# A change to a kernel

A Trainium2 kernel in Tile for eight cores. Each change is traced through the code before it is run; then its result is given, and at the end why.

## The inputs

From the reference program:

~~~python
D_MODEL = 1024
BATCH = 1
SEQ = 2048
DEPTH = 1
D_MIX = D_MODEL
HEAD_DIM = 64
N_Q_HEADS = 8
N_KV_HEADS = 2
Q_PER_KV = N_Q_HEADS // N_KV_HEADS
D_ATTN = N_Q_HEADS * HEAD_DIM
D_CONV = D_MIX - D_ATTN
CONV_WIDTH = 31
WINDOW = 128
BLOCK = 128
N_BUCKETS = 32
MAX_EXACT = N_BUCKETS // 2
MAX_DISTANCE = 128
D_FF = int(math.ceil(8 * D_MODEL / 3 / 256) * 256)
EPS = 1e-6
D_Q = N_Q_HEADS * HEAD_DIM
D_KV = N_KV_HEADS * HEAD_DIM
D_IN = D_Q + 2 * D_KV + 2 * D_CONV
kernel_name = "hymba_conformer_swa_sink_hybrid"
_drawn_inputs = setup_float32
def setup_float32(seed: int = 0) -> dict:
    key = jax.random.key(0)
    ks = jax.random.split(key, 20)
    f = jnp.float32
    nrm = lambda k, shp, sc: jax.random.normal(k, shp, f) * sc
    gain = lambda k, n: 1.0 + 0.05 * jax.random.normal(k, (n,), f)
    return {
        "x": jax.random.normal(ks[0], (BATCH, SEQ, D_MODEL), f),
        "mix_pre_g": gain(ks[1], D_MODEL),
        "mix_post_g": gain(ks[2], D_MODEL),
        "ffn_pre_g": gain(ks[3], D_MODEL),
        "ffn_post_g": gain(ks[4], D_MODEL),
        "w_in": nrm(ks[5], (D_MODEL, D_IN), D_MODEL ** -0.5),
        "conv_dw": nrm(ks[6], (CONV_WIDTH, D_CONV), CONV_WIDTH ** -0.5),
        "conv_dw_b": nrm(ks[7], (D_CONV,), 0.02),
        "conv_ln_g": gain(ks[8], D_CONV),
        "conv_ln_b": nrm(ks[9], (D_CONV,), 0.02),
        "w_conv_pw": nrm(ks[10], (D_CONV, D_CONV), D_CONV ** -0.5),
        "attn_sinks": nrm(ks[11], (N_Q_HEADS,), 0.5),
        "rel_bias": nrm(ks[12], (N_BUCKETS, N_Q_HEADS), 0.5),
        "w_out": nrm(ks[13], (D_MIX, D_MODEL), D_MIX ** -0.5),
        "w_gate": nrm(ks[14], (D_MODEL, D_FF), D_MODEL ** -0.5),
        "w_up": nrm(ks[15], (D_MODEL, D_FF), D_MODEL ** -0.5),
        "w_down": nrm(ks[16], (D_FF, D_MODEL), D_FF ** -0.5),
    }
def setup_float32(seed=0):
    import zlib
    import numpy as np
    out = dict(_drawn_inputs(seed))
    spreads = {}
    factors = {'conv_ln_b': 3.676, 'attn_sinks': 8.0}
    for name, (base, spread) in spreads.items():
        noise = np.random.default_rng([zlib.crc32(name.encode()), seed]).standard_normal(out[name].shape)
        drawn = base * np.exp(spread * noise) if base else spread * noise
        out[name] = __import__('jax').numpy.asarray(drawn.astype(out[name].dtype))
    for name, factor in factors.items():
        out[name] = (out[name] * factor).astype(out[name].dtype)
    return out
def setup_inputs():
    return {k: jnp.asarray(v).astype(jnp.bfloat16) for k, v in setup_float32(0).items()}
~~~

## The kernel

This version passes the check below.

~~~python
import math
import ml_dtypes
import numpy as np
import concourse.bass as bass
from concourse import mybir
from concourse.libnrt import PhysicalAddress, get_dma_mask_from_physical, logical_to_physical_core_id
BF = mybir.dt.bfloat16
F32 = mybir.dt.float32
ACTF = mybir.ActivationFunctionType
ALU = mybir.AluOpType
AX = mybir.AxisListType
ET = mybir.EngineType
P = 128
D = 1024
DFF = 2816
NJ = DFF // P
FA = 1920
EPS = 1e-6
NEG = -1e30
def input_shard_spec():
    return {}
def _bucket(d):
    if d < 16:
        return d
    v = 16 + int(math.log(d / 16) / math.log(128 / 16) * 16)
    return min(v, 31)
def _consts():
    bf = ml_dtypes.bfloat16
    c = np.zeros((P, 352), np.float32)
    c[:, 0:128] = np.eye(P)
    c[:, 128:256] = np.eye(P)[::-1]
    for p in range(P):
        c[p, 256 + p % 32] = 1.0
    for j in range(4):
        for m in range(8):
            c[4 * m + j, 288 + j * 8 + m] = 0.5
    e = np.zeros((33, 384), np.float32)
    for i in range(384):
        d = 255 - i
        if 0 <= d < 128:
            e[_bucket(d), i] = 1.0
        else:
            e[32, i] = 1.0
    f = np.zeros((8, P, 2), np.float32)
    f[1:, :, 0] = 1.0
    f[0, :, 1] = NEG
    return c.astype(bf), e.astype(bf), f
def kernel(tc, ins, outs):
    nc = tc.nc
    with nc.allow_non_contiguous_dma(reason="small parameter vectors"):
        with (
            tc.tile_pool(name="sb", bufs=1) as sb,
            tc.tile_pool(name="wk", bufs=2) as wk,
            tc.tile_pool(name="psum", bufs=1, space=bass.MemoryType.PSUM) as pp,
        ):
            _body(tc, nc, ins, outs[0], sb, wk, pp)
def _body(tc, nc, ins, out, sb, wk, pp):
    x = ins["x"]
    cst_np, e_np, f_np = _consts()
    cst_d = nc.inline_tensor(cst_np, name="cst_d")
    e_d = nc.inline_tensor(e_np, name="e_d")
    f_d = nc.inline_tensor(f_np, name="f_d")
    r_d = nc.dram_tensor("rline", (8, 384), BF)
    pid = nc.sync.partition_id()
    pe, ve, ac, po = nc.tensor, nc.vector, nc.scalar, nc.gpsimd
    def ps(shape, tag, dt=F32):
        return pp.tile(shape, dt, name="ps_" + tag, tag=tag, bufs={"A": 2, "B": 2, "S": 2, "T": 1, "C": 1}[tag])
    def tl(shape, name, dt=BF, tag=None):
        return sb.tile(shape, dt, name=name, tag=tag or name, bufs=1)
    win = tl([P, 8, 1792], "win", tag="big")
    wg = tl([P, 8, FA], "wg", tag="wgt")
    wu = tl([P, 8, FA], "wu")
    ar1 = tl([P, 8192], "ar1", tag="arena1")
    ar2 = tl([P, 8192], "ar2", tag="arena2")
    wo = tl([P, 8, D], "wo", tag="arena3")
    prob = ar1[:, 0:4096].rearrange("p (b h k) -> p b h k", b=2, h=8)
    hb1 = ar1[:, 4096:6144].rearrange("p (h k) -> p h k", h=8)
    hb0 = ar1[:, 6144:7168].rearrange("p (h k) -> p h k", h=8)
    xh = ar1[:, 7168:8192]
    wd = ar2[:, 0:4096].rearrange("p (m c) -> p m c", c=32)
    xT = ar2[:, 4096:7168].rearrange("p (c t) -> p c t", c=8)
    sq = ar2[:, 7168:8192].rearrange("p (c t) -> p c t", c=4)
    ar4 = tl([P, 7424], "ar4", tag="arena4")
    y = ar4[:, 0:1024].rearrange("p (c t) -> p c t", c=4)
    mixT = ar4[:, 1024:3072].rearrange("p (c t) -> p c t", c=8)
    wpw = ar4[:, 3072:5120].rearrange("p (c n) -> p c n", c=4)
    qT = ar4[:, 5120:6144].rearrange("p (g t) -> p g t", g=4)
    abw = ar4[:, 6144:6656].rearrange("p (a t) -> p a t", a=4)
    kT = ar4[:, 6656:7040]
    v = ar4[:, 7040:7424].rearrange("p (t d) -> p t d", t=3)
    ar5 = tl([P, 10496], "ar5", tag="arena5")
    xn2 = ar5[:, 0:2048].rearrange("p (b d) -> p b d", b=2)
    pt2 = ar5[:, 2048:4096].rearrange("p (b d) -> p b d", b=2)
    sh4 = ar5[:, 4096:8704].rearrange("p (b d) -> p b d", b=4)
    th2 = ar5[:, 8704:9280].rearrange("p (b d) -> p b d", b=2)
    hc2 = ar5[:, 9280:9856].rearrange("p (b d) -> p b d", b=2)
    abs_ = ar5[:, 9856:10368].rearrange("p (a t) -> p a t", a=2)
    wsc = ar5[:, 10368:10496]
    cst = tl([P, 352], "cst")
    ident, anti = cst[:, 0:128], cst[:, 128:256]
    xo = tl([P, 2, D], "xo")
    hnT = tl([P, 8, 256], "hnT")
    gpost = tl([P, 2, D], "gpost")
    gpre = tl([P, 2, 8], "gpre")
    nhalf = tl([P, 4], "nhalf", F32)
    ew = ar1[0:33, 512:896]
    rba = tl([33, 8], "rba")
    dwn = ar1[0:32, 896:1408]
    flg = tl([P, 2], "flg", F32)
    cvec = tl([P, 3, 4], "cvec")
    snk = tl([P, 8], "snk")
    rsb = ar1[0:8, 1408:1792]
    win_d = ins["w_in"].rearrange("(p c) n -> p c n", c=8)
    wg_d = ins["w_gate"].rearrange("(p c) n -> p c n", c=8)
    wu_d = ins["w_up"].rearrange("(p c) n -> p c n", c=8)
    order = tc.manual_schedule(engines={ET.PE, ET.SP, ET.DVE, ET.Activation, ET.Pool})
    order.__enter__()
    ac.dma_start(out=rba[0:32, :], in_=ins["rel_bias"][:, :])
    ac.dma_start(out=ew, in_=e_d[:, :])
    ac.dma_start(out=cst[:], in_=cst_d[:, :])
    ac.dma_start(out=gpre[:, 0, :], in_=ins["mix_pre_g"].rearrange("(p c) -> p c", c=8))
    nc.sync.dma_start(out=xo[:, 0, :], in_=x[0, bass.ds(pid * 256, 128), :])
    nc.sync.dma_start(out=xo[:, 1, :], in_=x[0, bass.ds(pid * 256 + 128, 128), :])
    nc.sync.dma_start(out=xh, in_=x[0, bass.ds((pid * 256 + 1920) % 2048, 128), :])
    nc.sync.dma_start(out=win[:, :, 512:768], in_=win_d[:, :, 512:768])
    zer = ar1[:, 0:512]
    ve.memset(zer, 0.0)
    ve.memset(dwn, 0.0)
    ve.memset(rba[32:33, :], NEG)
    ve.memset(nhalf[:], -0.5)
    po.dma_start(out=dwn[1:32, :], in_=ins["conv_dw"][:, :])
    def rstd(dst, s0, s1=None):
        if s1 is None:
            po.tensor_scalar(dst, s0, D * EPS, None, ALU.add)
        else:
            po.tensor_scalar(dst, s1, s0, D * EPS, ALU.add, ALU.add)
        po.tensor_tensor(dst, dst, nhalf[:, 0:1], ALU.pow)
    def warm(n, tag="B"):
        wps = ps([P, 512], tag)
        for _ in range(n):
            src = zer if tag == "B" else gpost[:, 0, 0:512]
            pe.matmul(wps[:], lhsT=src[:, 0:128], rhs=src, start=True, stop=True)
    warm(5)
    rps = ps([8, 384], "C")
    pe.matmul(rps[:], lhsT=rba[:], rhs=ew, start=True, stop=True)
    ve.tensor_copy(rsb, rps[:])
    nc.sync.dma_start(out=r_d[:, :], in_=rsb)
    nc.sync.dma_start(out=flg[:], in_=f_d[bass.ds(pid, 1), :, :].rearrange("a p f -> (a p) f"))
    nc.sync.dma_start(out=win[:, :, 0:512], in_=win_d[:, :, 0:512])
    nc.sync.dma_start(out=hb1, in_=bass.AP(r_d, 0, [[1, P], [384, 8], [1, 256]]))
    for lo in (0, 256):
        for base in (1280, 768):
            nc.sync.dma_start(
                out=win[:, :, base + lo : base + lo + 256], in_=win_d[:, :, base + lo : base + lo + 256]
            )
    po.dma_start(out=snk[:], in_=ins["attn_sinks"][:].unsqueeze(0).to_broadcast([P, 8]))
    for i, n in enumerate(["conv_dw_b", "conv_ln_g", "conv_ln_b"]):
        po.dma_start(out=cvec[:, i, :], in_=ins[n].rearrange("(c p) -> p c", p=P))
    po.dma_start(out=gpre[:, 1, :], in_=ins["ffn_pre_g"].rearrange("(p c) -> p c", c=8))
    nc.sync.dma_start(out=wo[0:64, 0:4, :], in_=ins["w_out"][0:256, :].rearrange("(g p) n -> p g n", p=64))
    nc.sync.dma_start(out=wo[64:128, 0:4, :], in_=ins["w_out"][256:512, :].rearrange("(g p) n -> p g n", p=64))
    nc.sync.dma_start(out=wpw, in_=ins["w_conv_pw"].rearrange("(c p) n -> p c n", p=P))
    nc.sync.dma_start(out=wo[:, 4:8, :], in_=ins["w_out"][512:1024, :].rearrange("(c p) n -> p c n", p=P))
    nc.sync.dma_start(out=gpost[:, 0, :], in_=ins["mix_post_g"][:].unsqueeze(0).to_broadcast([P, D]))
    for a, b in ((0, 640), (640, 1280), (1280, 1920)):
        nc.sync.dma_start(out=wg[:, :, a:b], in_=wg_d[:, :, a:b])
        nc.sync.dma_start(out=wu[:, :, a:b], in_=wu_d[:, :, a:b])
    nc.sync.dma_start(out=gpost[:, 1, :], in_=ins["ffn_post_g"][:].unsqueeze(0).to_broadcast([P, D]))
    warm(2)
    wsp = ps([P, 16, 8], "C")
    for g in range(16):
        for j in range(4):
            pe.matmul(
                wsp[32 * j : 32 * j + 32, g, :],
                lhsT=dwn[:, 32 * g : 32 * g + 32],
                rhs=cst[0:32, 288 + 8 * j : 296 + 8 * j],
                start=True, stop=True,
            )
    gpf = tl([P, 2, 8], "gpf", F32)
    cv = tl([P, 3, 4], "cv", F32)
    cvh = tl([P, 2, 4], "cvh", F32)
    nsnk = tl([P, 8], "nsnk", F32)
    def wd_part(c):
        ve.tensor_tensor(
            wd[:, 32 * c : 32 * c + 32, :],
            wsc[:, 32 * c : 32 * c + 32].unsqueeze(2).to_broadcast([P, 32, 32]),
            cst[:, 256:288].unsqueeze(1).to_broadcast([P, 32, 32]),
            ALU.mult,
        )
    def transpose8(xn, tags):
        tp = [ps([P, n, P], tag, BF) for n, tag in zip((5, 3), tags)]
        xnv = xn.rearrange("t (p c) -> t c p", c=8)
        for c in range(8):
            pe.transpose(tp[c // 5][:, c % 5, :], xnv[:, c, :], ident)
        return tp
    def scale_evac(dst, tp, gi):
        ve.tensor_tensor(
            dst[:, 0:5, :], tp[0][:], gpre[:, gi, 0:5].unsqueeze(2).to_broadcast([P, 5, P]), ALU.mult
        )
        for c in range(5, 8):
            ac.activation(dst[:, c, :], tp[1][:, c - 5, :], ACTF.Copy, scale=gpf[:, gi, c : c + 1])
    ssx = tl([P, 4], "ssx", F32)
    rsx = tl([P, 4], "rsx", F32)
    xsrc = [xh, xo[:, 0, :], xo[:, 1, :]]
    xns, tps = {}, {}
    def x_stat(t):
        junk = wk.tile([P, D], BF, name="junk", bufs=1)
        if t == 1:
            ac.activation(junk[:, 0:576], xsrc[t][:, 0:576], ACTF.Square, accum_out=ssx[:, 1:2])
            jk2 = wk.tile([P, 512], BF, name="tmp")
            ve.scalar_tensor_tensor(
                jk2[:, 0:448], xsrc[t][:, 576:D], 1.0, xsrc[t][:, 576:D], ALU.mult, ALU.mult, accum_out=ssx[:, 3:4]
            )
            rstd(rsx[:, 1:2], ssx[:, 1:2], ssx[:, 3:4])
        else:
            ac.activation(junk[:], xsrc[t], ACTF.Square, accum_out=ssx[:, t : t + 1])
            rstd(rsx[:, t : t + 1], ssx[:, t : t + 1])
    def x_scale(t):
        xns[t] = xn2[:, t // 2, :]
        if t == 0:
            ve.tensor_scalar(xns[t], xsrc[t], rsx[:, 0:1], flg[:, 0:1], ALU.mult, ALU.mult)
        else:
            ve.tensor_scalar(xns[t], xsrc[t], rsx[:, t : t + 1], None, ALU.mult)
    def x_evac(t):
        scale_evac(xT[:, :, t * P : (t + 1) * P], tps[t], 0)
    x_stat(1)
    ve.tensor_scalar(gpre[:, 0, :], gpre[:, 0, :], 32.0, None, ALU.mult)
    ve.tensor_copy(gpf[:, 0, :], gpre[:, 0, :])
    warm(4)
    x_scale(1)
    tps[1] = transpose8(xns[1], "SS")
    x_stat(2)
    x_scale(2)
    tps[2] = transpose8(xns[2], "AB")
    x_stat(0)
    x_evac(1)
    x_scale(0)
    tps[0] = transpose8(xns[0], "AB")
    ac.copy(wsc, wsp[:].rearrange("p a b -> p (a b)"))
    x_evac(2)
    x_evac(0)
    po.tensor_scalar(nsnk[:], snk[:], -1.0, None, ALU.mult)
    po.tensor_copy(cv, cvec[:])
    po.tensor_scalar(cvh[:], cv[:, 1:3, :], 0.5, None, ALU.mult)
    po.tensor_scalar(gpre[:, 1, :], gpre[:, 1, :], 32.0, None, ALU.mult)
    po.tensor_copy(gpf[:, 1, :], gpre[:, 1, :])
    vp = ps([P, 3, P], "B")
    def v_tile(t):
        for c in range(8):
            pe.matmul(
                vp[:, t, :], lhsT=xT[:, c, t * P : (t + 1) * P], rhs=win[:, c, 640:768], start=c == 0, stop=c == 7
            )
    v_tile(1)
    v_tile(2)
    kp = ps([P, 384], "B")
    for c in range(8):
        pe.matmul(kp[:], lhsT=win[:, c, 512:640], rhs=xT[:, c, :], start=c == 0, stop=c == 7)
    v_tile(0)
    ac.copy(kT, kp[:])
    ac.copy(v, vp[:])
    wd_part(0)
    for gp in range(2):
        qp = ps([P, 2, 256], "A")
        for gi in range(2):
            g = gp * 2 + gi
            for c in range(8):
                for a in range(2):
                    pe.matmul(
                        qp[64 * a : 64 * a + 64, gi, :],
                        lhsT=win[:, c, a * 256 + g * 64 : a * 256 + g * 64 + 64],
                        rhs=xT[:, c, 128:384], start=c == 0, stop=c == 7,
                    )
        ac.mul(qT[:, gp * 2 : gp * 2 + 2, :], qp[:], 0.125)
    wd_part(1)
    ve.tensor_scalar(hb0, hb1[:, :, 0:128], flg[:, 1:2], None, ALU.add)
    wd_part(2)
    wd_part(3)
    mx = tl([P, 2, 8], "mx", F32)
    nm = tl([P, 2, 8], "nm", F32)
    sm = tl([P, 2, 8], "sm", F32)
    es = tl([P, 2, 8], "es", F32)
    rd = tl([P, 2, 8], "rd", F32)
    spd = {}
    def s_mm(b, gp, tags="SS"):
        sps = spd[b, gp] = [ps([P, 2, 256], tag) for tag in tags]
        for a in range(2):
            h0 = a * 4 + gp * 2
            if b == 0:
                pe.matmul(sps[a][:, :, 0:128], lhsT=anti, rhs=hb0[:, h0 : h0 + 2, :],
                          start=True, stop=False, skip_group_check=True)
                pe.matmul(sps[a][:, :, 128:256], lhsT=anti, rhs=hb1[:, h0 : h0 + 2, 128:256],
                          start=False, stop=False, skip_group_check=True)
            else:
                pe.matmul(sps[a][:], lhsT=anti, rhs=hb1[:, h0 : h0 + 2, :],
                          start=True, stop=False, skip_group_check=True)
        for gi in range(2):
            for a in range(2):
                pe.matmul(
                    sps[a][:, gi, :],
                    lhsT=qT[64 * a : 64 * a + 64, gp * 2 + gi, b * P : (b + 1) * P],
                    rhs=kT[64 * a : 64 * a + 64, b * P : b * P + 256],
                    start=False, stop=gi == 1, skip_group_check=True,
                )
    def s_max(b, gp, a):
        hs = slice(a * 4 + gp * 2, a * 4 + gp * 2 + 2)
        ve.tensor_reduce(mx[:, b, hs], spd[b, gp][a][:], AX.X, ALU.max)
        ve.scalar_tensor_tensor(nm[:, b, hs], mx[:, b, hs], -1.0, nsnk[:, hs], ALU.mult, ALU.min)
    def s_exp(b, gp, a):
        for gi in range(2):
            h = a * 4 + gp * 2 + gi
            ac.activation(
                prob[:, b, h, :], spd[b, gp][a][:, gi, :], ACTF.Exp,
                bias=nm[:, b, h : h + 1], accum_out=sm[:, b, h : h + 1],
            )
    def norm_sum(b):
        ve.tensor_tensor(es[:, b, :], nm[:, b, :], nsnk[:], ALU.subtract)
        ac.activation(es[:, b, :], es[:, b, :], ACTF.Exp)
        ve.tensor_tensor(sm[:, b, :], sm[:, b, :], es[:, b, :], ALU.add)
        ve.reciprocal(rd[:, b, :], sm[:, b, :])
    def norm_p(b, hs, act=()):
        for h in hs:
            if h in act:
                ac.activation(prob[:, b, h, :], prob[:, b, h, :], ACTF.Copy, scale=rd[:, b, h : h + 1])
                continue
            ve.tensor_scalar(prob[:, b, h, :], prob[:, b, h, :], rd[:, b, h : h + 1], None, ALU.mult)
    yps, glus = {}, {}
    glu_cols = [(96, 160, 0, 157), (253, 131, 157, 128)]
    def glu(c, t):
        x0, n, _, _ = glu_cols[t]
        ap_ = ps([P, n], "A")
        gp_ = ps([P, n], "B")
        for k in range(8):
            pe.matmul(gp_[:], lhsT=win[:, k, 1280 + c * P : 1408 + c * P], rhs=xT[:, k, x0 : x0 + n], start=k == 0, stop=k == 7)
        for k in range(8):
            pe.matmul(ap_[:], lhsT=win[:, k, 768 + c * P : 896 + c * P], rhs=xT[:, k, x0 : x0 + n], start=k == 0, stop=k == 7)
        th = th2[:, c % 2, 0:n]
        ac.activation(th, gp_[:], ACTF.Tanh, scale=0.5)
        glus[c, t] = th, ap_
    def glu_m(c, t):
        n = glu_cols[t][1]
        th, ap_ = glus[c, t]
        ve.scalar_tensor_tensor(hc2[:, c % 2, 0:n], th, 1.0, ap_[:], ALU.add, ALU.mult)
    def glu_sh(c, t):
        _, n, s0, w = glu_cols[t]
        hc = hc2[:, c % 2, 0:n]
        sh = sh4[:, c, :].rearrange("p (g t) -> p g t", g=4)
        for gg in range(4):
            for j in range(4):
                idx = gg * 4 + j
                cp_ = po.tensor_copy if idx % 4 == 2 or (c < 3 and idx in (4, 12)) else ac.copy if idx in (9, 15) else ve.tensor_copy
                cp_(sh[32 * j : 32 * j + 32, gg, s0 : s0 + w], hc[32 * gg : 32 * gg + 32, j : j + w])
    def taps(c, t):
        sh = sh4[:, c, :].rearrange("p (g t) -> p g t", g=4)
        if c == 0:
            yps[t] = ps([P, 4, P], "CT"[t])
        for m in range(8):
            for gg in range(4):
                pe.matmul(
                    yps[t][32 * gg : 32 * gg + 32, c, :],
                    lhsT=wd[:, (4 * c + gg) * 8 + m, :],
                    rhs=sh[:, gg, 1 + 4 * m + t * P : 129 + 4 * m + t * P],
                    start=m == 0, stop=m == 7,
                )
    def taps_y(c, t):
        ac.activation(y[:, c, t * P : (t + 1) * P], yps[t][:, c, :], ACTF.Identity, bias=cv[:, 0, c : c + 1])
    def taps_sq(t, cs):
        ts = slice(t * P, (t + 1) * P)
        ve.tensor_tensor(sq[:, cs, ts], y[:, cs, ts], y[:, cs, ts], ALU.mult)
    ptd = {}
    def trp(b, a, tag):
        tp = ps([P, 2, 4, P], tag, BF)
        for hf in range(2):
            for g in range(4):
                pe.transpose(tp[:, hf, g, :], prob[:, b, a * 4 + g, hf * P : (hf + 1) * P], ident)
        pt = ptd[b, a] = pt2[:, a, :].rearrange("p (f g q) -> p f g q", f=2, g=4)
        (ve.tensor_copy if a and b else ac.copy)(pt, tp[:])
    def pv(b, tag):
        op = ps([P, 4, P], tag)
        for hf in range(2):
            for a in range(2):
                pe.matmul(
                    op[64 * a : 64 * a + 64].rearrange("p g q -> p (g q)"),
                    lhsT=v[:, b + hf, 64 * a : 64 * a + 64],
                    rhs=ptd[b, a][:, hf].rearrange("p g q -> p (g q)"),
                    start=hf == 0, stop=hf == 1,
                )
        ve.tensor_copy(mixT[:, 0:4, b * P : (b + 1) * P], op[:])
    mps = {}
    def wout_half(t, ks, ns=(0, 1)):
        if t not in mps:
            mps[t] = [ps([P, 512], "AB"[n]) for n in range(2)]
        for n in ns:
            for k in ks:
                pe.matmul(
                    mps[t][n][:], lhsT=mixT[:, k, t * P : (t + 1) * P], rhs=wo[:, k, n * 512 : (n + 1) * 512],
                    start=k == 0, stop=k == 7,
                )
    onec = tl([P, 1], "onec")
    ve.memset(onec[:], 1.0 / 512)
    abb, stp, abp = {}, {}, {}
    def ln_stats(t):
        stp[t] = ps([P, 2], "C")
        for i, src in enumerate((y, sq)):
            for c in range(4):
                pe.matmul(
                    stp[t][:, i : i + 1], lhsT=src[:, c, t * P : (t + 1) * P], rhs=onec[:], start=c == 0, stop=c == 3
                )
    def ln_a(t):
        st = wk.tile([P, 4], F32, name="st")
        ve.tensor_copy(st[:, 0:1], stp[t][:, 0:1])
        ve.tensor_tensor(st[:, 1:2], st[:, 0:1], st[:, 0:1], ALU.mult)
        ve.tensor_tensor(st[:, 2:3], stp[t][:, 1:2], st[:, 1:2], ALU.subtract)
        po.tensor_scalar(st[:, 2:3], st[:, 2:3], 0.0, EPS, ALU.max, ALU.add)
        po.tensor_tensor(st[:, 3:4], st[:, 2:3], nhalf[:, 0:1], ALU.pow)
        abb[t] = st
    def ln_b(t):
        st = abb[t]
        rb = st[:, 3:4].to_broadcast([P, P])
        ve.tensor_copy(abw[:, 2 * t, :], rb)
        ve.tensor_tensor(abw[:, 2 * t + 1, :], rb, st[:, 0:1].to_broadcast([P, P]), ALU.mult)
    def ln_bcast(t):
        abp[t] = ps([P, 2, P], "C")
        for i in range(2):
            pe.matmul(abp[t][:, i, :], lhsT=abw[:, 2 * t + i, :], rhs=ident, start=True, stop=True)
    def ln_z(t):
        ts = slice(t * P, (t + 1) * P)
        ve.tensor_copy(abs_[:, :, ts], abp[t][:])
        ve.tensor_tensor(y[:, :, ts], y[:, :, ts], abs_[:, 0, ts].unsqueeze(1).to_broadcast([P, 4, P]), ALU.mult)
        ve.tensor_tensor(y[:, :, ts], y[:, :, ts], abs_[:, 1, ts].unsqueeze(1).to_broadcast([P, 4, P]), ALU.subtract)
    def ln_silu(t, cs=range(4)):
        ts = slice(t * P, (t + 1) * P)
        for c in cs:
            ac.activation(y[:, c, ts], y[:, c, ts], ACTF.Silu, bias=cv[:, 2, c : c + 1], scale=cv[:, 1, c : c + 1])
    th32 = ar2[:, 7168:8192].bitcast(F32).rearrange("p (c t) -> p c t", c=4)
    def ln_half(t):
        ts = slice(t * P, (t + 1) * P)
        for c in range(4):
            ve.tensor_scalar(y[:, c, ts], y[:, c, ts], cvh[:, 0, c : c + 1], cvh[:, 1, c : c + 1], ALU.mult, ALU.add)
        ac.activation(th32, y[:, :, ts], ACTF.Tanh)
    def ln_silu_t(t):
        ts = slice(t * P, (t + 1) * P)
        ve.scalar_tensor_tensor(y[:, :, ts], th32, 1.0, y[:, :, ts], ALU.add, ALU.mult)
    def pointwise(t):
        ts = slice(t * P, (t + 1) * P)
        cp = ps([P, 4, P], "CS"[t])
        for k in range(4):
            for m in range(4):
                pe.matmul(
                    cp[:, m, :], lhsT=wpw[:, k, m * P : (m + 1) * P], rhs=y[:, k, ts],
                    start=k == 0 and m == 0, stop=k == 3, skip_group_check=True,
                )
        ve.tensor_copy(mixT[:, 4:8, ts], cp[:])
    sst, rst = {}, {}
    mgd = {}
    def mid_a(t):
        mp = mps[t]
        ss = sst[t] = wk.tile([P, 6], F32, name="ss")
        rs = rst[t] = wk.tile([P, 2], F32, name="rs")
        mg = mgd[t] = wk.tile([P, 2, 512], BF, name="mg", bufs=1)
        for n in range(2):
            junk = wk.tile([P, D], BF, name="junk", bufs=1)
            ac.activation(junk[:, 0:512], mp[n][:], ACTF.Square, accum_out=ss[:, n : n + 1])
            ve.tensor_tensor(mg[:, n, :], mp[n][:], gpost[:, 0, n * 512 : (n + 1) * 512], ALU.mult)
        rstd(rs[:, 0:1], ss[:, 0:1], ss[:, 1:2])
    def mid_b(t, n):
        ss, rs = sst[t], rst[t]
        ns = slice(n * 512, (n + 1) * 512)
        ve.scalar_tensor_tensor(xo[:, t, ns], mgd[t][:, n, :], rs[:, 0:1], xo[:, t, ns], ALU.mult, ALU.add)
        junk = wk.tile([P, D], BF, name="junk", bufs=1)
        ac.activation(junk[:, 0:512], xo[:, t, ns], ACTF.Square, accum_out=ss[:, 3 + n : 4 + n])
    def mid_c(t):
        rstd(rst[t][:, 1:2], sst[t][:, 3:4], sst[t][:, 4:5])
    def mid_d(t):
        xns[t] = xn2[:, t % 2, :]
        ve.tensor_scalar(xns[t], xo[:, t, :], rst[t][:, 1:2], None, ALU.mult)
    def mid_tr(t):
        scale_evac(hnT[:, :, t * P : (t + 1) * P], transpose8(xns[t], "TC"), 1)
    glu(0, 0)
    glu_m(0, 0)
    glu_sh(0, 0)
    glu(1, 0)
    s_mm(0, 0)
    taps(0, 0)
    glu_m(1, 0)
    glu_sh(1, 0)
    s_max(0, 0, 0)
    s_max(0, 0, 1)
    s_exp(0, 0, 0)
    taps_y(0, 0)
    glu(2, 0)
    s_exp(0, 0, 1)
    glu_m(2, 0)
    glu_sh(2, 0)
    s_mm(0, 1, "TS")
    taps(1, 0)
    taps_y(1, 0)
    s_max(0, 1, 0)
    s_max(0, 1, 1)
    s_exp(0, 1, 0)
    glu(3, 0)
    glu_m(3, 0)
    glu_sh(3, 0)
    s_exp(0, 1, 1)
    taps(2, 0)
    taps_y(2, 0)
    taps_sq(0, slice(0, 3))
    glu(0, 1)
    norm_sum(0)
    taps(3, 0)
    taps_y(3, 0)
    taps_sq(0, slice(3, 4))
    ln_stats(0)
    norm_p(0, range(0, 4), range(0, 4))
    ln_a(0)
    norm_p(0, range(4, 8))
    glu(1, 1)
    trp(0, 0, "T")
    glu_m(0, 1)
    ln_b(0)
    trp(0, 1, "S")
    ln_bcast(0)
    glu_m(1, 1)
    ln_z(0)
    ln_half(0)
    pv(0, "T")
    s_mm(1, 0)
    glu(2, 1)
    ln_silu_t(0)
    glu_sh(0, 1)
    pointwise(0)
    glu_m(2, 1)
    s_max(1, 0, 0)
    s_max(1, 0, 1)
    s_exp(1, 0, 0)
    s_exp(1, 0, 1)
    wout_half(0, range(0, 4))
    wout_half(0, range(4, 8))
    glu_sh(1, 1)
    glu_sh(2, 1)
    ve.tensor_scalar(gpost[:, 0, :], gpost[:, 0, :], 32.0, None, ALU.mult)
    glu(3, 1)
    s_mm(1, 1)
    glu_m(3, 1)
    mid_a(0)
    s_max(1, 1, 0)
    s_exp(1, 1, 0)
    taps(0, 1)
    taps(1, 1)
    mid_b(0, 0)
    mid_b(0, 1)
    taps_y(0, 1)
    taps_y(1, 1)
    mid_c(0)
    s_max(1, 1, 1)
    s_exp(1, 1, 1)
    mid_d(0)
    glu_sh(3, 1)
    taps(2, 1)
    taps_y(2, 1)
    norm_sum(1)
    taps(3, 1)
    taps_y(3, 1)
    sg0 = wk.tile([P, 256], BF, name="sg")
    ac.activation(sg0[:, 0:1], nhalf[:, 0:1], ACTF.Silu)
    mid_tr(0)
    norm_p(1, range(0, 8))
    trp(1, 0, "S")
    trp(1, 1, "S")
    taps_sq(1, slice(0, 4))
    pv(1, "S")
    wout_half(1, range(0, 4))
    ln_stats(1)
    ln_a(1)
    ln_b(1)
    wgub = tl([P, 8, 1792], "wgub", tag="big")
    for a, b in ((FA, 2432), (2432, DFF)):
        nc.sync.dma_start(out=wgub[:, :, a - FA : b - FA], in_=wg_d[:, :, a:b])
        nc.sync.dma_start(out=wgub[:, :, 896 + a - FA : 896 + b - FA], in_=wu_d[:, :, a:b])
    wdn_d = ins["w_down"].rearrange("(j p) n -> p j n", p=P)
    wdn = [tl([P, 8192], "wdn%d" % i, tag="arena%d" % (i + 1)) for i in range(3)]
    for i in range(3):
        n = 8 if i < 2 else 6
        nc.sync.dma_start(
            out=wdn[i][:, 0 : n * D].rearrange("p (j d) -> p j d", d=D), in_=wdn_d[:, 8 * i : 8 * i + n, :]
        )
    ff = tl([P, NJ, 256], "ff")
    def gate_up(j, t0, n, tag):
        if j * P < FA:
            wgs, wus = wg[:, :, j * P : (j + 1) * P], wu[:, :, j * P : (j + 1) * P]
        else:
            o = j * P - FA
            wgs, wus = wgub[:, :, o : o + P], wgub[:, :, 896 + o : 896 + o + P]
        gu = ps([P, 2, n], tag)
        for i, w in enumerate((wgs, wus)):
            for k in range(8):
                pe.matmul(gu[:, i, :], lhsT=w[:, k, :], rhs=hnT[:, k, t0 : t0 + n], start=k == 0, stop=k == 7)
        sg = wk.tile([P, 256], BF, name="sg")
        ac.activation(sg[:, 0:n], gu[:, 0, :], ACTF.Silu)
        ve.tensor_tensor(ff[:, j, t0 : t0 + n], sg[:, 0:n], gu[:, 1, :], ALU.mult)
    NS = 10
    after = {
        0: lambda: (ln_bcast(1), ln_z(1)),
        1: lambda: ln_silu(1, (0,)),
        2: lambda: ln_silu(1, (1,)),
        3: lambda: ln_silu(1, (2,)),
        4: lambda: ln_silu(1, (3,)),
        6: lambda: pointwise(1),
        7: lambda: wout_half(1, range(4, 8)),
        8: lambda: mid_a(1),
        10: lambda: mid_b(1, 0),
        11: lambda: mid_b(1, 1),
        12: lambda: mid_c(1),
        14: lambda: mid_d(1),
        16: lambda: mid_tr(1),
    }
    for j in range(NJ):
        gate_up(j, 0, P, "S" if j < NS else "SAB"[j % 3])
        if j in after:
            after[j]()
        if j == 14:
            recv_at = tl([P, 7424], "recv_a", tag="arena4")
            recv_a = recv_at[:, 0 : 7 * D].rearrange("p (r d) -> p r d", r=7)
            ar5b = tl([P, 10496], "ar5b", tag="arena5")
            recv_b = ar5b[:, 0:8192].rearrange("p (r d) -> p r d", r=8)
        if 15 <= j:
            for r in (2 * (j - 15), 2 * (j - 15) + 1):
                ve.memset(recv_a[:, r, :] if r < 7 else recv_b[:, r - 6, :], 0.0)
    fin_a = tl([P, D], "fin_a")
    units = [(0, 64, 0), (64, 32, 512), (96, 32, 768)]
    xob = ar5b[:, 8192:9216]
    gpb = {64: ar5b[:, 9216:9728], 32: ar5b[:, 9728:9984]}
    psum_mask = {64: tl([P, P], "mask64", F32), 32: tl([P, P], "mask32", F32)}
    for m in (64, 32):
        w = 8 * m
        for q in range(P // m):
            qp = slice(m * q, m * q + m)
            nc.sync.dma_start(
                out=gpb[m][qp, :], in_=ins["ffn_post_g"][q * w : (q + 1) * w].unsqueeze(0).to_broadcast([m, w])
            )
            for t0, mm, off in units:
                if mm == m:
                    nc.sync.dma_start(out=xob[qp, off : off + w], in_=xo[t0 : t0 + m, 1, q * w : (q + 1) * w])
            for q2 in range(P // m):
                po.tensor_copy(psum_mask[m][qp, m * q2 : m * q2 + m], ident[qp, qp])
        po.tensor_scalar(gpb[m], gpb[m], 32.0, None, ALU.mult)
    po.tensor_scalar(gpost[:, 1, :], gpost[:, 1, :], 32.0, None, ALU.mult)
    def wdn_rhs(j, n, w=512):
        return wdn[j // 8][:, (j % 8) * D + n * w : (j % 8) * D + (n + 1) * w]
    dpa = []
    def down_a_mm():
        dpa.extend(ps([P, 512], "AB"[n]) for n in range(2))
        for n in range(2):
            for j in range(NJ):
                pe.matmul(dpa[n][:], lhsT=ff[:, j, 0:P], rhs=wdn_rhs(j, n), start=j == 0, stop=j == NJ - 1)
    def down_a():
        dp = dpa
        ss = wk.tile([P, 6], F32, name="ss")
        rs = wk.tile([P, 2], F32, name="rs")
        for n in range(2):
            junk = wk.tile([P, D], BF, name="junk", bufs=1)
            ac.activation(junk[:, 0:512], dp[n][:], ACTF.Square, accum_out=ss[:, n : n + 1])
        rstd(rs[:, 0:1], ss[:, 0:1], ss[:, 1:2])
        for n in range(2):
            ns = slice(n * 512, (n + 1) * 512)
            tmp = wk.tile([P, 512], BF, name="tmp")
            ve.scalar_tensor_tensor(tmp[:], dp[n][:], rs[:, 0:1], gpost[:, 1, ns], ALU.mult, ALU.mult)
            ve.tensor_tensor(fin_a[:, ns], tmp[:], xo[:, 0, ns], ALU.add)
    dps = {}
    def down_b_mm(u, js):
        t0, m, off = units[u]
        w = 8 * m
        if js[0] == 0:
            dps[u] = ps([P, w], "S")
        for j in js:
            for q in range(P // m):
                pe.matmul(
                    dps[u][m * q : m * q + m, :], lhsT=ff[:, j, P + t0 : P + t0 + m], rhs=wdn_rhs(j, q, w),
                    start=j == 0, stop=j == NJ - 1,
                )
    def down_b(u):
        t0, m, off = units[u]
        w = 8 * m
        dp = dps[u]
        ss = wk.tile([P, 6], F32, name="ss")
        rs = wk.tile([P, 2], F32, name="rs")
        junk = wk.tile([P, D], BF, name="junk", bufs=1)
        ac.activation(junk[:, 0:w], dp[:], ACTF.Square, accum_out=ss[:, 0:1])
        tmp = wk.tile([P, 512], BF, name="tmp")
        ve.tensor_tensor(tmp[:, 0:w], dp[:], gpb[m], ALU.mult)
        sp_ = ps([P, 1], "C")
        pe.matmul(sp_[:], lhsT=psum_mask[m][:], rhs=ss[:, 0:1], start=True, stop=True)
        ve.tensor_scalar(rs[:, 0:1], sp_[:], D * EPS, None, ALU.add)
        po.tensor_tensor(rs[:, 0:1], rs[:, 0:1], nhalf[:, 0:1], ALU.pow)
        ve.scalar_tensor_tensor(
            recv_b[:, 0, off : off + w], tmp[:, 0:w], rs[:, 0:1], xob[:, off : off + w], ALU.mult, ALU.add
        )
    def gather(cc, i, dst, src):
        for arm in tc.SwitchCoreId([ET.Pool], n=128):
            rank = arm.logical % 8
            root = logical_to_physical_core_id(arm.logical - rank, arm.node_id_4, trn_type="TRN2")
            if rank == 0:
                total = 0
                for r in range(1, 8):
                    peer = logical_to_physical_core_id(arm.logical + r, arm.node_id_4, trn_type="TRN2")
                    total += get_dma_mask_from_physical(peer, root).bit_count()
                if i == 0:
                    cc.wait_entry_barrier(synchronizes=[recv_a, recv_b[:, 1:8, :]])
                cc.wait_inc(cc.sems[i], total, acquire=[dst(slice(1, 8))])
            else:
                pa = PhysicalAddress.from_phys(root, node_id=arm.node_id_4)
                cc.remote_dma(
                    dst(rank), src, remote_sem=cc.sems[i], pid=pa.pnc, routing_id=pa.rid,
                    dma_engine_mask=get_dma_mask_from_physical(arm.pa.phys, root),
                )
    down_a_mm()
    gate_up(0, P, P, "S")
    down_a()
    order.__exit__(None, None, None)
    with (
        tc.manual_schedule(engines={ET.PE, ET.SP, ET.DVE, ET.Activation}),
        tc.collective(replica_groups=[list(range(8))], shared_outs=[recv_a, recv_b[:, 1:8, :]], sems=4) as cc,
    ):
        gather(cc, 0, lambda r: recv_a[:, r - 1 if isinstance(r, int) else slice(0, 7), :], fin_a[:])
        nc.sync.dma_start(out=out[0, 0:P, :], in_=fin_a[:])
        nc.sync.dma_start(
            out=out[0, 256:2048, :].rearrange("(r i p) d -> p r i d", i=2, p=P)[:, :, 0, :], in_=recv_a
        )
        for j in range(1, NJ):
            gate_up(j, P, P, "SC"[j % 2] if j < 4 else "SAB"[j % 3])
        down_b_mm(0, range(NJ))
        for u in range(3):
            if u < 2:
                down_b_mm(u + 1, range(0, 8))
            down_b(u)
            if u < 2:
                down_b_mm(u + 1, range(8, NJ))
            t0, m, off = units[u]
            w = 8 * m
            gather(cc, 1 + u, lambda r: recv_b[:, r, off : off + w], recv_b[:, 0, off : off + w])
            for q in range(P // m):
                eng = nc.scalar if u == 2 and q % 2 else nc.sync
                eng.dma_start(
                    out=out[0, :, q * w : (q + 1) * w]
                    .rearrange("(r i p) d -> p r i d", p=m, i=256 // m)[:, :, (P + t0) // m, :],
                    in_=recv_b[m * q : m * q + m, :, off : off + w],
                )
~~~

## The check

Each version is built for the chip and then run in the instruction-level simulator with its race detector on. The run must end, and the outputs must be finite and agree with the reference within bounds. A version can fail by a data race, a semaphore race, a deadlock, NaN or inf, wrong values, a read of memory that it has not written, or a refusal by the build. The simulator fills memory that was never written with NaN and refuses most reads of bytes that still belong to an earlier tile. Tile gives a tile its slot at its first write; tiles of one tag take their slots in the order in which the code first writes them, while other ready work may be reordered; a deadlock over slots is found when the kernel is built.

## Change 1, to the kernel above

~~~diff
--- before.py
+++ after.py
@@ -312,9 +312,10 @@
                 prob[:, b, h, :], spd[b, gp][a][:, gi, :], ACTF.Exp,
                 bias=nm[:, b, h : h + 1], accum_out=sm[:, b, h : h + 1],
             )
-    def norm_sum(b):
+    def norm_es(b):
         ve.tensor_tensor(es[:, b, :], nm[:, b, :], nsnk[:], ALU.subtract)
         ac.activation(es[:, b, :], es[:, b, :], ACTF.Exp)
+    def norm_sum(b):
         ve.tensor_tensor(sm[:, b, :], sm[:, b, :], es[:, b, :], ALU.add)
         ve.reciprocal(rd[:, b, :], sm[:, b, :])
     def norm_p(b, hs, act=()):
@@ -347,7 +348,7 @@
         for gg in range(4):
             for j in range(4):
                 idx = gg * 4 + j
-                cp_ = po.tensor_copy if idx % 4 == 2 or (c < 3 and idx in (4, 12)) else ac.copy if idx in (9, 15) else ve.tensor_copy
+                cp_ = po.tensor_copy if idx % 4 == 2 or (c < 3 and idx in (4, 12)) else ac.copy if idx in (9, 15) or (c == 3 and t and idx in (5, 13)) else ve.tensor_copy
                 cp_(sh[32 * j : 32 * j + 32, gg, s0 : s0 + w], hc[32 * gg : 32 * gg + 32, j : j + w])
     def taps(c, t):
         sh = sh4[:, c, :].rearrange("p (g t) -> p g t", g=4)
@@ -432,14 +433,18 @@
         for c in cs:
             ac.activation(y[:, c, ts], y[:, c, ts], ACTF.Silu, bias=cv[:, 2, c : c + 1], scale=cv[:, 1, c : c + 1])
     th32 = ar2[:, 7168:8192].bitcast(F32).rearrange("p (c t) -> p c t", c=4)
+    zz = ar1[:, 6144:6656].rearrange("p (c t) -> p c t", c=4)
     def ln_half(t):
         ts = slice(t * P, (t + 1) * P)
         for c in range(4):
-            ve.tensor_scalar(y[:, c, ts], y[:, c, ts], cvh[:, 0, c : c + 1], cvh[:, 1, c : c + 1], ALU.mult, ALU.add)
-        ac.activation(th32, y[:, :, ts], ACTF.Tanh)
+            ac.activation(
+                th32[:, c, :], y[:, c, ts], ACTF.Tanh, bias=cvh[:, 1, c : c + 1], scale=cvh[:, 0, c : c + 1]
+            )
+            ve.tensor_scalar(zz[:, c, :], y[:, c, ts], cvh[:, 0, c : c + 1], cvh[:, 1, c : c + 1], ALU.mult, ALU.add)
     def ln_silu_t(t):
         ts = slice(t * P, (t + 1) * P)
-        ve.scalar_tensor_tensor(y[:, :, ts], th32, 1.0, y[:, :, ts], ALU.add, ALU.mult)
+        for c in range(0, 4, 2):
+            ve.scalar_tensor_tensor(y[:, c : c + 2, ts], th32[:, c : c + 2, :], 1.0, zz[:, c : c + 2, :], ALU.add, ALU.mult)
     def pointwise(t):
         ts = slice(t * P, (t + 1) * P)
         cp = ps([P, 4, P], "CS"[t])
@@ -474,7 +479,7 @@
         xns[t] = xn2[:, t % 2, :]
         ve.tensor_scalar(xns[t], xo[:, t, :], rst[t][:, 1:2], None, ALU.mult)
     def mid_tr(t):
-        scale_evac(hnT[:, :, t * P : (t + 1) * P], transpose8(xns[t], "TC"), 1)
+        scale_evac(hnT[:, :, t * P : (t + 1) * P], transpose8(xns[t], "TS"[t == 0] + "C"), 1)
     glu(0, 0)
     glu_m(0, 0)
     glu_sh(0, 0)
@@ -484,10 +489,10 @@
     glu_m(1, 0)
     glu_sh(1, 0)
     s_max(0, 0, 0)
+    glu(2, 0)
     s_max(0, 0, 1)
     s_exp(0, 0, 0)
     taps_y(0, 0)
-    glu(2, 0)
     s_exp(0, 0, 1)
     glu_m(2, 0)
     glu_sh(2, 0)
@@ -501,73 +506,76 @@
     glu_m(3, 0)
     glu_sh(3, 0)
     s_exp(0, 1, 1)
+    norm_es(0)
     taps(2, 0)
     taps_y(2, 0)
+    norm_sum(0)
     taps_sq(0, slice(0, 3))
     glu(0, 1)
-    norm_sum(0)
     taps(3, 0)
     taps_y(3, 0)
+    norm_p(0, range(0, 4))
     taps_sq(0, slice(3, 4))
     ln_stats(0)
-    norm_p(0, range(0, 4), range(0, 4))
+    trp(0, 0, "T")
+    s_mm(1, 0)
     ln_a(0)
     norm_p(0, range(4, 8))
     glu(1, 1)
-    trp(0, 0, "T")
+    trp(0, 1, "T")
+    ln_b(0)
+    ln_bcast(0)
     glu_m(0, 1)
-    ln_b(0)
-    trp(0, 1, "S")
-    ln_bcast(0)
-    glu_m(1, 1)
     ln_z(0)
     ln_half(0)
-    pv(0, "T")
-    s_mm(1, 0)
-    glu(2, 1)
     ln_silu_t(0)
-    glu_sh(0, 1)
-    pointwise(0)
-    glu_m(2, 1)
+    glu_m(1, 1)
     s_max(1, 0, 0)
     s_max(1, 0, 1)
+    glu(2, 1)
+    pv(0, "T")
+    pointwise(0)
     s_exp(1, 0, 0)
     s_exp(1, 0, 1)
+    glu_sh(0, 1)
     wout_half(0, range(0, 4))
+    s_mm(1, 1, "TS")
+    glu_m(2, 1)
+    glu_sh(1, 1)
+    s_max(1, 1, 0)
+    s_max(1, 1, 1)
+    s_exp(1, 1, 0)
+    s_exp(1, 1, 1)
+    norm_es(1)
+    ve.tensor_scalar(gpost[:, 0, :], gpost[:, 0, :], 32.0, None, ALU.mult)
     wout_half(0, range(4, 8))
-    glu_sh(1, 1)
     glu_sh(2, 1)
-    ve.tensor_scalar(gpost[:, 0, :], gpost[:, 0, :], 32.0, None, ALU.mult)
     glu(3, 1)
-    s_mm(1, 1)
-    glu_m(3, 1)
     mid_a(0)
-    s_max(1, 1, 0)
-    s_exp(1, 1, 0)
+    sg0 = wk.tile([P, 256], BF, name="sg")
+    ac.activation(sg0[:, 0:1], nhalf[:, 0:1], ACTF.Silu)
+    norm_sum(1)
+    norm_p(1, range(0, 4))
     taps(0, 1)
     taps(1, 1)
+    taps(2, 1)
     mid_b(0, 0)
     mid_b(0, 1)
-    taps_y(0, 1)
-    taps_y(1, 1)
+    trp(1, 0, "S")
+    glu_m(3, 1)
+    glu_sh(3, 1)
     mid_c(0)
-    s_max(1, 1, 1)
-    s_exp(1, 1, 1)
+    norm_p(1, range(4, 8))
     mid_d(0)
-    glu_sh(3, 1)
-    taps(2, 1)
-    taps_y(2, 1)
-    norm_sum(1)
+    for c in range(3):
+        taps_y(c, 1)
+    trp(1, 1, "S")
     taps(3, 1)
+    warm(3, "S")
+    mid_tr(0)
     taps_y(3, 1)
-    sg0 = wk.tile([P, 256], BF, name="sg")
-    ac.activation(sg0[:, 0:1], nhalf[:, 0:1], ACTF.Silu)
-    mid_tr(0)
-    norm_p(1, range(0, 8))
-    trp(1, 0, "S")
-    trp(1, 1, "S")
+    pv(1, "S")
     taps_sq(1, slice(0, 4))
-    pv(1, "S")
     wout_half(1, range(0, 4))
     ln_stats(1)
     ln_a(1)
~~~

### Trace

1. The diff, hunk by hunk.
   - `norm_sum` is split: `norm_es` takes the `es` subtract and Exp, `norm_sum` keeps the add and reciprocal.
   - `glu_sh`: for c=3, t=1, idx 5 and 13 move from DVE to `ac.copy`.
   - A new view `zz = ar1[:, 6144:6656]`. `ln_half` becomes four Tanh activations into `th32[:, c, :]` plus four affines into `zz`. `ln_silu_t` becomes two instructions over pairs of c.
   - `mid_tr` takes tags "SC" for t=0 and "TC" for t=1.
   - `glu(2, 0)` moves ahead of `s_max(0, 0, 1)`.
   - - The middle of the schedule is rewritten: T and S tiles change order, `trp(0, 1)` goes to "T", `s_mm(1, 1)` to "TS", and `warm(3, "S")` is new.

2. Ground for the slot check. PE, SP, DVE, Activation and Pool are all in `manual_schedule`, so each follows the written order. If, at a tile's first write, every access of the tile that held its slot is written earlier, no wait points forward. Each PSUM tag is walked on that basis. `bufs` is A 2, B 2, S 2, T 1, C 1.

3. Tags A and B. The A order is glu(0,0), glu(1,0), glu(2,0), glu(3,0), glu(0,1), glu(1,1), glu(2,1), mps0, glu(3,1), mps1.
   - The moved glu(2,0) takes glu(0,0)'s slot; `glu_m(0, 0)` is earlier.
   - glu(2,1) needs `glu_m(0, 1)`, which stands before `ln_z(0)`.
   - mps0, at `wout_half(0, range(0, 4))`, needs `glu_m(1, 1)`, which comes after `ln_silu_t(0)` and before it.
   - glu(3,1) needs `glu_m(2, 1)`, which now follows `s_mm(1, 1, "TS")`. Is that late? glu(3,1) is written after `glu_sh(2, 1)`, so no.
   - mps1 needs mps0, read in `mid_a(0)`.
   - The B gate tiles are read by the Tanh inside `glu` itself; mps0[1] is read by `mid_a(0)`. Both tags close.

4. Tag T. The order is spd[0,1][0], trp(0,0), trp(0,1), pv(0), spd[1,1][0], yps[1], then mid_tr(1).
   - trp(0,0) follows `s_exp(0, 1, 0)`. trp(0,1) follows trp(0,0)'s own `ac.copy`. pv(0) follows trp(0,1)'s copy.
   - spd[1,1][0] follows pv(0)'s `ve.tensor_copy(mixT...)`. yps[1], at `taps(0, 1)`, follows `s_exp(1, 1, 0)`.
   - Suspicion: yps[1] stays live until `taps_y(3, 1)`, which is now after `mid_tr(0)`. With the old "TC" that would be a cycle. `"TS"[t == 0]` indexes True as 1, giving "S", so mid_tr(0) does not ask for T. mid_tr(1) does, in the gate_up loop, after `taps_y(3, 1)`.

5. Tag S. The order is spd[0,0][0], spd[0,0][1], spd[0,1][1], spd[1,0][0], spd[1,0][1], spd[1,1][1], trp(1,0), trp(1,1), warm, mid_tr(0), pv(1).
   - `s_mm(1, 0)`, moved up, reuses the slots of spd[0,0][1] and spd[0,1][1]; their last readers `s_exp(0, 0, 1)` and `s_exp(0, 1, 1)` are earlier.
   - spd[1,1][1] needs `s_exp(1, 0, 0)`, which is earlier. trp(1,0) needs `s_exp(1, 0, 1)`; trp(1,1) needs `s_exp(1, 1, 1)`. Both are earlier.
   - The warm tile needs trp(1,0)'s copy, mid_tr needs trp(1,1)'s copy, and pv(1) needs only the warm matmuls, since nothing reads that tile.

6. Tag C. The order is yps[0], stp[0], abp[0], cp(0), mid_tr(0)'s second tile, stp[1].
   - stp[0] follows `taps_y(3, 0)`; abp[0] follows `ln_a(0)`; cp(0) follows `ln_z(0)`.
   - mid_tr's tile follows cp's copy into `mixT`; stp[1] follows the ACT evacuation in `scale_evac`. No forward wait is left in any of these five tags.

7. `zz` bytes. `ar1[:, 6144:7168]` is `hb0`, so does `zz` overwrite a bias in use? `hb0` is read only under `if b == 0` in `s_mm`. Both calls, `s_mm(0, 0)` and `s_mm(0, 1, "TS")`, precede `ln_half(0)`. `s_mm(1, ...)` reads `hb1`, 4096 to 6143. `zz` is 4×128 bf16 = 512 elements and ends at 6655, before `xh` at 7168. Both are slices of the one tile `ar1`, so Tile tracks the write against the PE reads. `zz` is written in full before `ln_silu_t` reads it, and only t=0 uses it.

8. `th32` shares bytes with `sq`, ar2 7168 to 8191. `ln_stats(0)` reads `sq` before the Tanh writes. `taps_sq(1, slice(0, 4))` comes long after `ln_silu_t(0)`. All four c are written, so no fp32 element is left as old bf16 data.

9. Arithmetic of the silu. `cvh` holds 0.5·gain and 0.5·bias in fp32. ACTIVATE computes func(scale·in + bias), with `[128,1]` pointer operands allowed, as the Trainium skill's ScalarE page states. So th = tanh(z) with z = 0.5(g·y+b), and (th+1)·z = silu(2z). The tanh argument is no longer rounded to bf16; `zz` is. Until `ln_silu_t`, y keeps the input for both readers; its write follows both in dependency order. The pairs c 0:2 and 2:4 cover all four.

10. Softmax split. `norm_es(0)` reads `nm[:, 0, :]`: the four s_max calls for b=0 precede it. `norm_sum(0)` follows `s_exp(0, 1, 1)`, so all eight `sm` columns exist. For b=1, `s_max(1, 1, 1)` precedes `norm_es(1)`, and `norm_sum(1)` follows all the exps. Heads 0–3 are normalized before each trp(b,0), heads 4–7 before each trp(b,1).

11. Two-buffer scratch.
    - `hc2`: glu_m(0,1) takes half 0 and glu_m(1,1) half 1. glu_sh(0,1) reads half 0 before glu_m(2,1) rewrites it. glu_sh(1,1) reads half 1 before glu_m(3,1). glu_sh(2,1) and glu_sh(3,1) follow their writers.
    - `th2`: glu(2,1) rewrites half 0 after glu_m(0,1); glu(3,1) rewrites half 1 after glu_m(1,1).
    - `pt2`: trp(1,0) and trp(1,1) write after pv(0) read both halves; pv(1) follows both.

12. Taps for t=1. taps(0..2,1) follow glu_sh(0..2,1); taps(3,1) follows glu_sh(3,1). yps[1] columns 0–2 are read by ACT before taps(3,1) starts a group in the same bank. The skill's PSUM page says the start flag clears bits, not data, and those groups are complete anyway. Tile serializes the engines on the bank.

13. The moved copies. idx 5 is gg=1, j=1, source and destination partitions 32–63. idx 13 is gg=3, j=1, source 96–127, destination 32–63. Both are SBUF-only, with legal quadrant starts, one input, and `t` is the function's parameter.

14. Attention and projection data. pv(0) precedes `wout_half(0, range(0, 4))`; pointwise(0), after `ln_silu_t(0)`, precedes its k 4–7. s_mm(1,1) falls between those halves but in other banks, so the open groups in A and B keep their bits. pv(1) precedes `wout_half(1, range(0, 4))`.

15. `warm(3, "S")` reads `gpost[:, 0, 0:512]`, loaded and scaled earlier, not the overwritten `zer`. Its output is 512 fp32, one bank. The ×32 scaling precedes `mid_a(0)`. `sg0`, moved up, only writes scratch from `nhalf`.

16. mid chain: mid_a, mid_b, mid_c, mid_d and mid_tr for t=0 stay in order. mid_tr's S tile is 5×128 bf16 = 1280 bytes, within a bank. `hnT` is filled before gate_up. `ln_stats(1)` follows `taps_y(3, 1)` and `taps_sq(1)`.

17. Weighing. No PSUM tag has a forward wait, every moved read has its writer ahead, and the formula is unchanged. The riskiest new access is `zz` over `hb0`, closed by `if b == 0` in `s_mm`. Next is T held across mid_tr(0), closed by `"TS"[t == 0]`. The forecast is that the version passes.

Verdict before the run: it passes the check (chance of passing: 92 in 100).

### Result

The version passed the check.

## Why change 1 passed

A near version deadlocked:

~~~text
concourse.bass_interp.DeadlockException: Deadlock detected!
Tile ps_T_1223 (needed by I-1225, InstMatmult from kernel.py::194) is waiting for a slot of tag 'T' of pool 'psum' (bufs=1); all of that tag's slots are held by ps_T_1037.
Tile wdn1_1278 (needed by I-1281, InstDMACopy from kernel.py::591) is waiting for a slot of tag 'arena2' of pool 'sb' (bufs=1); all of that tag's slots are held by ar2_109.
If the tiles on a line above must be live at the same time, raise bufs= for their tag or give some of them another tag.
Core 0, ins I-1226, InstMatmult from kernel.py::194 deadlocked waiting for instruction I-1225, InstMatmult from kernel.py::194 to start in instruction I-1226
[cut]
~~~

From that version to this one:

~~~diff
--- before.py
+++ after.py
@@ -480,5 +480,5 @@
         ve.tensor_scalar(xns[t], xo[:, t, :], rst[t][:, 1:2], None, ALU.mult)
     def mid_tr(t):
-        scale_evac(hnT[:, :, t * P : (t + 1) * P], transpose8(xns[t], "TC"), 1)
+        scale_evac(hnT[:, :, t * P : (t + 1) * P], transpose8(xns[t], "TS"[t == 0] + "C"), 1)
     glu(0, 0)
     glu_m(0, 0)
~~~

The place where this could most easily have broken is tag "T", which has one slot (`"T": 1`). `taps(0, 1)` allocates `yps[1]` there through `ps([P, 4, P], "CT"[t])`, and its last reader is `taps_y(3, 1)`. The change puts `mid_tr(0)` before that line. The body runs under `manual_schedule` with PE and Activation included, so each engine keeps the written order.

With "TC", the first transpose tile of `mid_tr(0)` waits for the slot of `yps[1]`. Its release needs `taps_y(3, 1)`, which stands behind the Activation copies of `scale_evac`. Those copies read the second transpose tile, and PE writes that tile only after the first one. This is a cycle.

The near version's message shows it: `ps_T_1223`, needed by an `InstMatmult` of line 194, the `pe.transpose` in `transpose8`, waits for tag 'T' with all slots held by `ps_T_1037`. The differing line changes the tags of `mid_tr(0)` alone, so the waiting tile is its first one, and the tile that takes tag T just before it is `yps[1]`. The `wdn1_1278` line is likely a consequence: `sq` is also a slice of `ar2`, and `taps_sq(1, slice(0, 4))` and `ln_stats(1)`, which use it, stand behind the stalled `mid_tr(0)`.

`"TS"[t == 0] + "C"` gives "SC" for t=0. Tag S has two slots, and the last access of each tile that can hold one of them is written before that point (nothing reads the warm tile). The unchanged order kept `taps_y(3, 1)` before `mid_tr(0)`, which protected "TC" there. The rule comes from the code and the message.

On a chip. No chip run of this version is shown, and a pass in the simulator leaves that open.

The trace in hindsight. The forecast was right. Step 4 decided it: it saw `yps[1]` live across `mid_tr(0)`, named the cycle that "TC" would make, and read `"TS"[t == 0]` correctly as "S" for t=0 and "T" for t=1.

Step 5 has one loose reason: "mid_tr needs trp(1,1)'s copy, and pv(1) needs only the warm matmuls". With two slots that order of reuse is possible; had the slots been taken the other way, the needed reader would be another earlier line, so no wait points forward.

Step 7's ranges recount correctly: 4×128 = 512, 6144 to 6655, below `xh` at 7168. Step 16's 5×128×2 = 1280 bytes is right.

The pass settles the slot doubts on tags T and S.

To carry over. When a manually scheduled change moves a tile's first write ahead of the last reader of another tile with the same tag, count the slots and check that the reader which frees one does not stand behind the waiting tile in an engine's order.
